# A change to a kernel

A Trainium2 kernel in Tile. Each change is traced through the code before it is run; then its result is given, and at the end why.

## The inputs

From the reference program:

~~~python
D_MODEL = 2048
BATCH = 1
SEQ = 256
DEPTH = 1
D_MIX = D_MODEL
D_SSM = D_MIX // 2
D_ATTN = D_MIX - D_SSM
HEAD_DIM = 64
N_HEADS = D_ATTN // HEAD_DIM
SSM_GROUP = 16
N_SSM_GROUPS = D_SSM // SSM_GROUP
SSM_STATE = 64
DILATIONS = ((128, 1), (512, 4), (2048, 16))
D_FF = ((8 * D_MODEL // 3 + 127) // 128) * 128
DT_MIN = 0.001
DT_MAX = 0.1
EPS = 1e-6
NEG_INF = -1e30
_first_inputs = first_inputs
_narrow_inputs = first_inputs
GRID_W = 64
CTX_LEN = 256
NH_A = 8
DK_A = 128
DV_A = 256
QK_A = NH_A * DK_A
V_A = NH_A * DV_A
CONV_W = 3
CHUNK = 64
M_INIT = -1e30
NH_B = 16
NKV_B = 4
HD_B = 128
Q_B = NH_B * HD_B
KV_B = NKV_B * HD_B
ROT_HALF = HD_B // 2
ROPE_THETA = 10000.0
Q_BLOCK = 128
ALPHA = (2 * DEPTH) ** 0.25
BETA = (8 * DEPTH) ** -0.25
KV_WIDTHS = (2 * QK_A, V_A, 4 * NH_A, KV_B, KV_B)
N_KV = 2 * QK_A + V_A + 4 * NH_A + 2 * KV_B
OUT_WIDTHS = (V_A, V_A, Q_B, Q_B, 2 * D_MODEL)
N_IN = N_KV + 2 * V_A + 2 * Q_B + 2 * D_MODEL
_drawn_inputs = setup_inputs
def setup_inputs(seed=0):
    out = dict(first_inputs(seed))
    for name, value in second_inputs(seed + 1).items():
        if name != "x":
            out[name + "_2"] = value
    return out
def setup_inputs(seed=0):
    import zlib
    import numpy as np
    out = dict(_drawn_inputs(seed))
    spreads = {}
    factors = {}
    for name, (base, spread) in spreads.items():
        noise = np.random.default_rng([zlib.crc32(name.encode()), seed]).standard_normal(out[name].shape)
        drawn = base * np.exp(spread * noise) if base else spread * noise
        out[name] = __import__('jax').numpy.asarray(drawn.astype(out[name].dtype))
    for name, factor in factors.items():
        out[name] = (out[name] * factor).astype(out[name].dtype)
    return out
~~~

## The kernel

This version passes the check below. Parts that the changes do not touch are left out, as marked.

~~~python
import math
from itertools import chain
import numpy as np
from concourse import mybir
import concourse.bass as bass
import concourse.tile as tile
F32 = mybir.dt.float32
F32R = mybir.dt.float32r
I32 = mybir.dt.int32
AF = mybir.ActivationFunctionType
OP = mybir.AluOpType
AX = mybir.AxisListType
PSUM = bass.MemoryType.PSUM
DRAM = bass.MemoryType.DRAM
P = 128
D = 2048
T = 256
FF = 5504
EPS = 1e-6
class Nul:
    def __getattr__(self, name):
        return self
    def __call__(self, *a, **k):
        return self
    def __getitem__(self, i):
        return self
    def __enter__(self):
        return self
    def __exit__(self, *a):
        return False
class Parts(tuple):
    pass
class Stream:
# ... lines 34 to 39 stand in the diff
        for key in plan or []:
            if key not in self.off:
                name, k0, nk, n0, w = key
                self.off[key] = at.get(name, 0)
                at[name] = at.get(name, 0) + P * nk * w
        self.units = []
        for p, (name, k0, nk, n0, w) in enumerate(plan or []):
            step = self.step(w)
            for u in range(0, nk, step):
                self.units.append((p, u, min(step, nk - u), w))
        self.asked, self.cur = [], 0
        self.nd = self.nh = self.ns = 0
        self.raw, self.parts = {}, {}
    @staticmethod
    def step(w):
        return 4 if w <= 256 else 2
    def ask(self, key):
        if self.plan is None:
            self.asked.append(key)
        else:
            assert self.plan[len(self.asked)] == key, (key, self.plan[len(self.asked)])
            self.asked.append(key)
    def load(self, upto):
        K = self.K
# ... lines 64 to 70 stand in the diff
            self.raw[self.nd] = r
            self.nd += 1
    def round(self, upto):
        K = self.K
# ... lines 75 to 81 stand in the diff
            K.nc.scalar.activation(hi[:, :nu * w], raw, AF.Copy)
            self.parts[self.nh] = hi, raw, nu * w
            self.nh += 1
    def split(self, upto):
        K = self.K
        while self.ns < min(upto, len(self.units)):
            hi, raw, n = self.parts[self.ns]
            lo = K.wpool.tile([P, 1024], F32R, tag="wlo", name="wlo", bufs=self.LO + 1)
            K.nc.vector.tensor_sub(lo[:, :n], raw, hi[:, :n].bitcast(F32))
            self.parts[self.ns] = hi, lo
            self.ns += 1
    def unit(self):
        if self.plan is None:
            return Nul(), Nul()
        i = self.cur
        self.cur += 1
        self.round(i + 1 + min(self.HI, i + 1))
        self.split(i + 1 + min(self.LO, i + 1))
        return self.parts.pop(i)
class Core:
    def __init__(self, nc, tc, a, plan):
        self.nc, self.tc, self.a = nc, tc, a
        self.dry = plan is None
        self.stream = Stream(self, plan)
        self.now = 0
        self.later = []
        self.side = []
        self.load = 0.0
        self.share = 1350.0
    def pools(self, ctx):
        tp = lambda **k: ctx.enter_context(self.tc.tile_pool(**k))
        self.raw = tp(name="raw", bufs=Stream.RAW)
        self.wpool = tp(name="wpool", bufs=1)
        self.big = tp(name="big", bufs=10)
        self.mid = tp(name="mid", bufs=10)
        self.con = tp(name="con", bufs=1)
        self.sm = tp(name="sm", bufs=4)
        self.accp = tp(name="accp", bufs=2, space=PSUM)
        self.tps = tp(name="tps", bufs=4, space=PSUM)
        self.dram = tp(name="scr", bufs=1, space=DRAM)
    def b8(self, name, shape=(P, 2048), dt=F32):
        return self.big.tile(list(shape), dt, tag="b8", name=name)
    def m4(self, name, shape=(P, 1024), dt=F32):
        return self.mid.tile(list(shape), dt, tag="m4", name=name)
    def t1(self, name, shape=(P, 256), dt=F32):
        return self.sm.tile(list(shape), dt, tag="t1", name=name, bufs=6)
    def t2(self, name, shape=(P, 514), dt=F32):
        return self.sm.tile(list(shape), dt, tag="t2", name=name, bufs=3)
    def s(self, name, shape, dt=F32, bufs=4):
        return self.sm.tile(list(shape), dt, tag=name, name=name, bufs=bufs)
    def c(self, name, shape, dt=F32):
        return self.con.tile(list(shape), dt, tag=name, name=name)
    def ps(self, name="tp", shape=(P, 512)):
        return self.tps.tile(list(shape), F32, tag="tp", name=name)
    def defer(self, ticks, fn):
        self.later.append([self.now + ticks, fn])
    def spawn(self, gen, first=False):
        task = [self.now, gen, False]
        self.side.insert(0 if first else len(self.side), task)
        return task
    def step(self, task):
        try:
            r = next(task[1])
        except StopIteration:
            task[2] = True
            self.side.remove(task)
            return 0.0
        cost, lag = r if isinstance(r, tuple) else (r, 0)
        task[0] = self.now + lag
        return cost
    def tick(self):
        self.now += 1
        due = [l for l in self.later if l[0] <= self.now]
        self.later = [l for l in self.later if l[0] > self.now]
        for _, fn in due:
            fn()
        self.load = max(0.0, self.load - self.share)
        for task in list(self.side):
            while not task[2] and task[0] <= self.now and self.load < self.share:
                self.load += self.step(task)
    def flush(self):
        while self.later:
            l = min(self.later, key=lambda l: l[0])
            self.later.remove(l)
            l[1]()
    def finish(self, *tasks):
        while not all(task[2] for task in tasks):
            self.now += 1
            for task in tasks:
                if not task[2]:
                    self.step(task)
    def gemm(self, form, name, kts, n0, w, xT, evac, early=False):
        nc = self.nc
# ... lines 175 to 181 stand in the diff
                hi, lo = self.stream.unit()
                for j in range(min(step, len(ks) - u0)):
                    xh, xl = xT[ks[u0 + j]]
                    first, last = i == 0, i == nK - 1
                    wh, wl = hi[:, j * w:(j + 1) * w], lo[:, j * w:(j + 1) * w]
                    if form == "B":
                        for t in range(2):
                            ts = slice(t * 128, t * 128 + 128)
                            o = acc[:, t, :w]
                            nc.tensor.matmul(o, xh[:, ts], wh, start=first, stop=False)
                            nc.tensor.matmul(o, xh[:, ts], wl, start=False, stop=False)
                            nc.tensor.matmul(o, xl[:, ts], wh, start=False, stop=last)
                    else:
                        for n in range(w // 128):
                            ns = slice(n * 128, n * 128 + 128)
                            o = acc[:, n // 2, n % 2 * 256:n % 2 * 256 + 256]
                            sk = dict(skip_group_check=True)
                            nc.tensor.matmul(o, wh[:, ns], xh, start=first and n % 2 == 0, stop=False, **sk)
                            nc.tensor.matmul(o, wh[:, ns], xl, start=False, stop=False, **sk)
                            nc.tensor.matmul(o, wl[:, ns], xh, start=False, stop=last, **sk)
                    i += 1
                self.tick()
        evac(acc)
    def gemm_apart(self, name, kts, n0, w, xT, evac, mid, at):
        nc = self.nc
        acc = self.accp.tile([P, 2, 512], F32, tag="acc", name="acc")
        ops = []
        for i in range(0, len(kts), 4):
            ks = kts[i:i + 4]
            self.stream.ask((name, ks[0], len(ks), n0, w))
            for u0 in range(0, len(ks), 4):
                hi, lo = self.stream.unit()
                for j in range(4):
                    ws = slice(j * w, j * w + w)
                    xh, xl = xT[ks[u0 + j]]
                    ops += [(xh, hi[:, ws]), (xh, lo[:, ws]), (xl, hi[:, ws])]
        for t in range(2):
            for i, (x, z) in enumerate(ops):
                if t and i == at:
                    mid()
                nc.tensor.matmul(acc[:, t, :w], x[:, t * 128:t * 128 + 128], z, start=i == 0, stop=i == len(ops) - 1)
            evac(acc, t)
    def new_xT(self, n=16, name="xT"):
        out = {}
        for k0 in range(0, n, 8):
            h = self.b8(name + "h", (P, 8, 256), F32R)
            l = self.b8(name + "l", (P, 8, 256), F32R)
            for k in range(min(8, n - k0)):
                out[k0 + k] = Parts((h[:, k, :], l[:, k, :]))
                out[k0 + k].two = tuple(z[:, k:min(k + 2, 8), :] for z in (h, l))
        return out
    def to_xT(self, src, kts, xT, gain=None):
        nc = self.nc
        for i in range(0, len(kts), 2):
            pair = kts[i:i + 2]
            p = self.ps("tr")
            for j, kt in enumerate(pair):
                for t in range(2):
                    o = j * 256 + t * 128
                    nc.tensor.transpose(p[:, o:o + 128], src(kt, t), self.ident[:])
# ... lines 242 to 270 left out
class Norm:
    def __init__(self, K, name, n):
        self.K, self.name = K, name
        self.ss = K.s(name + "ss", (P, 2, n), bufs=1)
# ... lines 275 to 277 left out
    def mean(self, width):
        K, v = self.K, self.K.nc.vector
        m = K.s(self.name + "ms", (P, 2), bufs=1)
# ... lines 281 to 284 left out
        K, m = self.K, self.mean(width)
        return K.rsqrt(m[:], (P, 2), self.name + "r")
def ffn(K, w, xT, rstd, h, finished, before_last=None):
# ... lines 288 to 293 left out
    def gate_up(b):
        start, width = blocks[b]
        G[b] = K.new_xT(8, "gT")
        for c0, cw in chunks(width):
# ... lines 298 to 307 left out
            K.gemm("B", w + "_w_gate", kx, n0, cw, xT, ev_gate, early=w == "ffn1" and n0 == 0)
            K.gemm("B", w + "_w_up", kx, n0, cw, xT, ev_up)
            ks = [c0 // 128 + k for k in range(cw // 128)]
            def turn(g=g, ks=ks, c0=c0, Gb=G[b]):
                K.to_xT(lambda kt, t: g[:, t, kt * 128 - c0:kt * 128 - c0 + 128], ks, Gb)
            K.defer(2, turn)
    def down(b):
        k0, nk = blocks[b][0] // 128, blocks[b][1] // 128
        for i, (n0, nw) in enumerate(chunks(D)):
# ... lines 317 to 322 left out
            K.gemm("B", w + "_w_down", [k0 + k for k in range(nk)], n0, nw, {k0 + k: G[b][k] for k in range(nk)}, ev)
# ... lines 324 to 338 left out
def exp_exact(K, x, shape, name, out):
    v = K.nc.vector
    n, r, p = (K.s(name + q, shape, bufs=1) for q in "nrp")
    i = K.s(name + "i", shape, I32, bufs=1)
# ... lines 343 to 352 left out
def ssm_prep(K):
# ... lines 354 to 365 left out
    K.mag = K.c("mag", sh)
    K.turn = K.c("turn", sh)
# ... lines 368 to 401 left out
    K.cfold = o
    x, y = K.m4("cx"), K.m4("cy")
    r3 = lambda z: z[:].rearrange("p (j o) -> p j o", j=32)
    b3 = lambda z: z[:, :, None].to_broadcast([P, 32, 32])
    v.tensor_tensor(r3(x), r3(cre), b3(fr), op=OP.mult)
    v.tensor_tensor(r3(y), r3(cim), b3(fi), op=OP.mult)
# ... lines 408 to 410 left out
    v.tensor_tensor(r3(cre), r3(cre), b3(fi), op=OP.mult)
    v.tensor_tensor(r3(cim), r3(cim), b3(fr), op=OP.mult)
# ... lines 413 to 415 left out
    K.steps = K.t1("steps")
    nc.gpsimd.dma_start(K.steps[:], a["steps"])
    K.rot = K.dram.tile([16, P, 1024], F32, name="rot")
# ... lines 419 to 440 left out
    K.cs = K.c("cs", (P, 2, 16))
# ... lines 442 to 445 left out
    K.modT = K.c("modT", (P, 2, 2, 16))
    K.gate = K.dram.tile([1, D], F32, name="gate")
def mod_rows(K, rows, thirds):
    nc, v, a = K.nc, K.nc.vector, K.a
    for third in thirds:
        for half in range(2):
# ... lines 452 to 472 left out
            for row in rows:
                acc = accs[row]
                if third < 2:
                    out = K.modT[:, row, third, half * 8:half * 8 + 8]
                    for q in range(0, 8, 4):
                        p = K.ps("mp", (P, 4, P))
                        for b in range(4):
                            nc.tensor.transpose(p[:, b], acc[:, (q + b) * 128:(q + b) * 128 + 128], K.ident[:])
# ... lines 481 to 492 left out
def layer_stats(K, x, name):
    v = K.nc.vector
    st = K.s(name + "st", (P, 4, 6), bufs=2)
    mv = K.s(name + "mv", (P, 2), bufs=2)
    e = K.s(name + "e", (P, 1), bufs=2)
# ... lines 498 to 504 left out
    K.cnorm = K.dram.tile([2, P, D], F32, name="cnorm")
# ... lines 506 to 514 left out
def token_row(K, r, name):
    nc = K.nc
    p = K.ps("row")
    for t in range(2):
        nc.tensor.transpose(p[:, t * 128:t * 128 + 128], r[:, t:t + 1].to_broadcast([P, P]), K.ident[:])
    row = K.s(name, (P, 256), bufs=1)
    nc.vector.tensor_copy(row[:], p[:, :256])
    return row
class TokenSquares:
    def __init__(self, K, name):
        self.K, self.name = K, name
        self.sum = None
    def add(self, x):
        K = self.K
# ... lines 529 to 534 left out
    def done(self, width):
        K, nc = self.K, self.K.nc
# ... lines 537 to 539 left out
        m = K.s(self.name + "ms", (P, 2), bufs=1)
        nc.vector.tensor_scalar(m[:], p[:, 0:2], 1.0 / width, EPS, op0=OP.mult, op1=OP.add)
        return K.rsqrt(m[:], (P, 2), self.name + "r")
def ssm_states(K, uT):
# ... lines 544 to 568 left out
    for jp in range(16):
# ... lines 570 to 579 left out
        for j in range(2):
            b = bs[j]
            v.tensor_tensor(w[:, :, j], b[:], c[:, j][:, None, :].to_broadcast([P, 2, 256]), op=OP.mult)
            v.tensor_tensor(t[:, :, j], b[:], e[:, j][:, None, :].to_broadcast([P, 2, 256]), op=OP.mult)
# ... lines 584 to 587 left out
        for ri in range(2):
            for j in range(2):
                m = K.mag[:, 2 * jp + j:2 * jp + j + 1].to_broadcast([P, 256])
# ... lines 591 to 618 left out
def attend1(K, qT, kT, vt, mix, sq):
# ... lines 620 to 640 left out
    def turn(kt, e):
# ... lines 642 to 644 left out
        for i in range(3):
            o = slice(i * 128, i * 128 + 128)
            nc.tensor.transpose(p[:, o], S[kt][:, e, o], K.ident[:])
# ... lines 648 to 679 left out
def conv(K, acc, kts, y, scale):
    nc, v = K.nc, K.nc.vector
    for n, kt in enumerate(kts):
# ... lines 683 to 693 left out
def ctx_columns(K, xT):
    nc, v = K.nc, K.nc.vector
    kx = list(range(16))
    K.ck = K.dram.tile([2, P, 1024], F32, name="ck")
    K.cv = K.dram.tile([2, P, 2048], F32, name="cv")
    K.cb = K.dram.tile([2, P, 1056], F32, name="cb")
    tasks = []
    for i in range(2):
        def after(acc, i=i):
# ... lines 703 to 706 left out
            for t in range(2):
                p = K.ps("ckp")
                for n in range(4):
                    nc.tensor.transpose(p[:, n * 128:n * 128 + 128], y[:, n, t * 128:t * 128 + 128], K.ident[:])
# ... lines 711 to 723 left out
    for n0 in range(0, 2048, 512):
        K.gemm("B", "w_in_2", kx, 2048 + n0, 512, xT, keep(K.cv, n0, 512))
    for n0, w in ((0, 288), (288, 256)):
# ... lines 727 to 735 left out
    K.gemm("B", "w_in_2", list(range(16)), 4096 + 544, 512, xT, ev)
def ctx_again(K, xT):
    nc, v = K.nc, K.nc.vector
    for q in range(4):
        x = K.m4("ca", (P, 4, 256))
        nc.sync.dma_start(x[:], K.cuT[:, 4 * q:4 * q + 4, :])
        if q % 2 == 0:
            xT.update({4 * q + k: z for k, z in K.new_xT(8, "cT").items()})
        yield 0, 2
        for k in range(4):
            hi, lo = xT[4 * q + k]
            nc.scalar.activation(hi, x[:, k], AF.Copy)
            v.tensor_sub(lo, x[:, k], hi.bitcast(F32))
        yield 1300
def next_norm(K, h, gain, name, xT, R, spill=None):
    N = Norm(K, name, 4)
    def fin(i):
        c = slice(i * 512, i * 512 + 512)
        for t in range(2):
            N.add(t, i, h[t][:, c])
            if spill is not None:
                K.nc.gpsimd.dma_start(spill[t, :, c], h[t][:, c])
        if i == 0:
            xT.update(K.new_xT())
        src = lambda kt, t: h[t][:, kt * 128:kt * 128 + 128]
        K.defer(2, lambda: K.to_xT(src, [4 * i + q for q in range(4)], xT, gain=gain))
        if i == 3:
            R[name] = N.done(D)
    return fin
def constants(K):
    nc, a = K.nc, K.a
    K.ident = K.c("ident", (P, P))
    nc.sync.dma_start(K.ident[:], a["ident"])
    g = K.c("gains", (P, 3, 16))
    nc.gpsimd.dma_start(g[:], a["gains"])
    K.gain = lambda i: (lambda kt: g[:, i, kt:kt + 1])
def constants1(K):
    nc, a = K.nc, K.a
    yield 0, 6
    for name, shape in (("ones", (P, 1)), ("mask1", (P, 384)), ("halfpi", (P, 1)), ("ssd", (P, 8)), ("glub", (P, 8)),
                        ("gain_ssm", (P, 8)), ("gain_attn", (P, 8)), ("convw", (P, 4, 16))):
        t = K.c(name, shape)
        nc.gpsimd.dma_start(t[:], a[name])
        setattr(K, name, t)
def block1(K):
    nc, v, a = K.nc, K.nc.vector, K.a
    kx = list(range(16))
    h = [K.b8(f"h{t}") for t in range(2)]
    constants(K)
    for n in range(4):
        for t in range(2):
# ... lines 787 to 793 stand in the diff
    if not K.dry:
        K.stream.round(1)
        K.stream.split(1)
    xT = K.new_xT()
    N = Norm(K, "n1", 4)
    src = lambda kt, t: h[t][:, kt * 128:kt * 128 + 128]
    R = {}
    for n in range(4):
        turn = lambda n=n: K.to_xT(src, [4 * n + i for i in range(4)], xT, gain=K.gain(0))
        if n:
            K.defer(2 * n - 1, turn)
        else:
            turn()
        for t in range(2):
            K.defer(2 * n + 1, lambda n=n, t=t: N.add(t, n, h[t][:, n * 512:n * 512 + 512]))
    K.defer(8, lambda: R.update(n1=N.done(D)))
    K.share = 1060.0
    early = [K.spawn(chain(constants1(K), mod_vectors(K), ctx_norm(K), ssm_prep(K), mod_rows(K, (0, 1), (0, 1))))]
    K.hspill = K.dram.tile([2, P, D], F32, name="hspill")
    xT2 = {}
    ffn(K, "ffn1", xT, lambda: R["n1"], h, next_norm(K, h, K.gain(1), "n2", xT2, R, K.hspill))
    K.finish(*early)
    K.share = 1600.0
    r2 = R["n2"]
    K.defer(5, lambda: R.update(rb=token_row(K, r2, "rb")))
    uT, qT, kT = (K.b8(n, (P, 8, 256)) for n in ("uT", "qT", "kT"))
    vt = K.b8("vt", (P, 2, 1024))
    def keepT(dst, i):
        def ev(acc):
            for q in range(2):
                o = dst[:, 4 * i + 2 * q:4 * i + 2 * q + 2, :]
                v.tensor_tensor(o, acc[:, q].rearrange("p (a b) -> p a b", a=2), R["rb"][:, None, :].to_broadcast([P, 2, 256]),
                                op=OP.mult)
        return ev
    for dst, n0 in ((uT, 3072), (qT, 0), (kT, 1024)):
        for i in range(2):
            K.gemm("T", "w_in", kx, n0 + 512 * i, 512, xT2, keepT(dst, i))
        if dst is uT:
            ssm = K.spawn(ssm_states(K, uT))
    cT = {}
    K.cuT = K.dram.tile([P, 16, 256], F32, name="cuT")
    def ctx_load(z):
        x = K.m4("cu", (P, 2, 512))
        for t in range(2):
            nc.gpsimd.dma_start(x[:, t], K.cnorm[t, :, z * 512:z * 512 + 512])
        return x
    def ctx_turn(x, k0):
        p = K.ps("tr")
        for j in range(2):
            for t in range(2):
                o = j * 256 + t * 128
                nc.tensor.transpose(p[:, o:o + 128], x[:, t, (k0 % 4 + j) * 128:(k0 % 4 + j) * 128 + 128], K.ident[:])
# ... lines 846 to 915 left out
    for i, n0 in enumerate(range(0, D, 512)):
# ... lines 917 to 921 left out
def affine(K, p, kt, row, dst):
    hi, lo = dst[kt].two
    x = K.t2("aff", (P, 2, 256))
# ... lines 925 to 932 left out
def log_sigmoid(K, x, sh, out):
    v = K.nc.vector
    y, t, p = (K.s("ls" + q, sh, bufs=1) for q in "ytp")
# ... lines 936 to 948 left out
def gate_rows(K, raw, m0):
    nc, v = K.nc, K.nc.vector
    g = K.s("gg", (P, 2, 32), bufs=1)
    v.tensor_tensor(g[:], raw, K.bif[:, None, :].to_broadcast([P, 2, 32]), op=OP.add)
    g5 = g[:].rearrange("p t (d k h) -> p t d k h", d=2, k=2)
    f, lf = K.s("gf", (P, 2, 2, 8), bufs=1), K.s("glf", (P, 2, 2, 8), bufs=1)
    ig = K.s("gi", (P, 2, 2, 8), bufs=1)
# ... lines 956 to 963 left out
    for src, dst in ((lf, rows[0]), (ig, rows[1])):
        for d in range(2):
            p = K.ps("gp")
            for t in range(2):
                nc.tensor.transpose(p[0:8, t * 128:t * 128 + 128], src[:, t, d, :], K.ident[:])
# ... lines 969 to 972 left out
    one = K.ones[0:8, 0:1].to_broadcast([8, 256])
    for d in range(2):
        x = (lambda z: z[:, 0, :]) if d == 0 else (lambda z: z[:, 1, ::-1])
        v.tensor_tensor_scan(x(b), one, x(rows[0]), 0.0, op0=OP.mult, op1=OP.add)
        v.tensor_sub(a[:, d, :], a[:, d, :], b[:, d, :])
        v.tensor_tensor_scan(x(M), one, x(a), -3e38, op0=OP.mult, op1=OP.max)
        if m0 is not None:
            v.tensor_scalar(M[:, d, :], M[:, d, :], m0[:, d:d + 1], None, op0=OP.max)
    K.gr = b, a, M
    yield 3500
def rows_to_cols(K, rows, name):
    nc = K.nc
    out = K.s(name, (P, 2, 2, 8), bufs=1)
    p = K.ps("rc")
    for t in range(2):
        for d in range(2):
            o = (t * 2 + d) * 8
            nc.tensor.transpose(p[:, o:o + 8], rows[:, d, t * 128:t * 128 + 128], K.ident[0:8, 0:8])
    nc.vector.tensor_copy(out[:].rearrange("p t d h -> p (t d h)"), p[:, :32])
    return out
def ctx_post(K):
    nc, v = K.nc, K.nc.vector
    raw = K.s("craw", (P, 2, 32), bufs=1)
    for t in range(2):
        nc.gpsimd.dma_start(raw[:, t], K.cb[t, :, 0:32])
    yield 0, 2
    yield from gate_rows(K, raw[:], None)
    b, a, M = K.gr
    K.m0 = K.c("m0", (8, 2))
    nx = K.s("cnx", (8, 2), bufs=1)
    w = K.t2("cw", (8, 2, 256))
    for d, end in ((0, 255), (1, 0)):
        v.tensor_add(K.m0[:, d:d + 1], b[:, d, end:end + 1], M[:, d, end:end + 1])
        v.tensor_scalar(nx[:, d:d + 1], M[:, d, end:end + 1], -1.0, None, op0=OP.mult)
        nc.scalar.activation(w[:, d], a[:, d], AF.Exp, bias=nx[:, d:d + 1])
    yield 400, 2
    wT = rows_to_cols(K, w, "cwT")
    K.m0c = K.c("m0c", (P, 2, 8))
    p = K.ps("m0p")
    for d in range(2):
        nc.tensor.matmul(p[:, d * 8:d * 8 + 8], K.m0[:, d:d + 1].to_broadcast([8, P]), K.ident[0:8, 0:8], start=True, stop=True)
    v.tensor_copy(K.m0c[:].rearrange("p d h -> p (d h)"), p[:, :16])
    K.C0 = K.dram.tile([8, P, 2, 257], F32, name="C0")
    for h in range(8):
        if h % 4 == 0:
            k = K.m4("cpk", (P, 2, 512))
            kh, kl = (K.m4(n, (P, 2, 512), F32R) for n in ("cpkh", "cpkl"))
            for t in range(2):
                nc.gpsimd.dma_start(k[:, t], K.ck[t, :, h * 128:h * 128 + 512])
        x = K.m4("cpv", (P, 2, 258))
# ... lines 1023 to 1029 stand in the diff
            v.tensor_sub(kl[:], k[:], kh[:].bitcast(F32))
            yield 1100
        for d in range(2):
            yh, yl = (K.t2(n, (P, 2, 258), F32R) for n in ("cph", "cpl"))
            for t in range(2):
                nc.scalar.activation(yh[:, t], x[:, t], AF.Copy, scale=wT[:, t, d, h:h + 1])
            yield 0, 1
            for t in range(2):
                v.scalar_tensor_tensor(yl[:, t], x[:, t], wT[:, t, d, h:h + 1], yh[:, t].bitcast(F32), op0=OP.mult,
                                       op1=OP.subtract)
            yield 800, 2
            p = K.ps("cp")
            hs = slice(h % 4 * 128, h % 4 * 128 + 128)
            for t in range(2):
                for i, (l, r) in enumerate(((kh, yh), (kh, yl), (kl, yh))):
                    nc.tensor.matmul(p[:, :258], l[:, t, hs], r[:, t], start=t + i == 0, stop=t + i == 3)
            o = K.t2("cpo", (P, 257))
            nc.scalar.activation(o[:], p[:, :257], AF.Copy)
            nc.gpsimd.dma_start(K.C0[h, :, d, :], o[:])
            yield 100
    kb = K.m4("ckb", (P, 2, 512))
    for t in range(2):
        nc.gpsimd.dma_start(kb[:, t], K.cb[t, :, 32:544])
    K.kbT = K.dram.tile([P, 4, 256], F32, name="kbT")
    out = K.m4("ckbT", (P, 4, 256))
    yield 0, 2
    yield from key_norm(K, kb, None, out, 0)
    nc.gpsimd.dma_start(K.kbT[:], out[:])
def head_rms(K, x, name):
    nc, v = K.nc, K.nc.vector
    sq = K.m4("hsq", (P, 2, 512))
    nc.scalar.activation(sq[:], x[:], AF.Square)
    ss = K.s(name + "ss", (P, 8))
    v.tensor_reduce(ss[:], sq[:].rearrange("p t (h e) -> p (t h) e", h=4), axis=AX.X, op=OP.add)
    v.tensor_scalar(ss[:], ss[:], 1.0 / 128, EPS, op0=OP.mult, op1=OP.add)
    return K.rsqrt(ss[:], (P, 8), name)
def rope(K, x, cs, out):
    v = K.nc.vector
    tmp = K.m4("rt", (P, 2, 512))
    for t in range(2):
        b4 = lambda z: z[:, t][:, None, :].to_broadcast([P, 4, 128])
        h4 = lambda z: z[:, t].rearrange("p (h e) -> p h e", h=4)
        v.tensor_tensor(h4(out), h4(x), b4(cs[0]), op=OP.mult)
        y = x[:, t].rearrange("p (h b s e) -> p h b s e", h=4, b=2, s=2)
        z = tmp[:, t].rearrange("p (h b s e) -> p h b s e", h=4, b=2, s=2)
        w = cs[1][:, t].rearrange("p (b s e) -> p b s e", b=2, s=2)
        for s in range(2):
            for b in range(2):
                v.tensor_tensor(z[:, :, b, s], y[:, :, b, 1 - s], w[:, b, s][:, None, :].to_broadcast([P, 4, 32]), op=OP.mult)
    v.tensor_add(out[:], out[:], tmp[:])
def key_norm(K, x, cs, outT, n0):
# ... lines 1081 to 1084 left out
    if cs is None:
        v.tensor_tensor(y[:].rearrange("p t (h e) -> p (t h) e", h=4), x[:].rearrange("p t (h e) -> p (t h) e", h=4),
                        K.knw[:, None, :].to_broadcast([P, 8, 128]), op=OP.mult)
# ... lines 1088 to 1090 left out
    v.tensor_tensor(y3, y3, r[:, :, None].to_broadcast([P, 8, 128]), op=OP.mult)
    yield 3500, 2
    for hp in range(2):
        p = K.ps("kt")
        for j in range(2):
            for t in range(2):
                o = j * 256 + t * 128
                h = 2 * hp + j
                nc.tensor.transpose(p[:, o:o + 128], y[:, t, h * 128:h * 128 + 128], K.ident[:])
        nc.scalar.activation(outT[:, 2 * hp:2 * hp + 2, n0:n0 + 256], p[:].rearrange("p (h t) -> p h t", h=2), AF.Copy)
    yield 0
def query_prep(K, c, x, qT):
# ... lines 1103 to 1105 left out
    r3 = r[:].rearrange("p (t h) -> p t h", t=2)
    v.tensor_scalar(K.qs[:, 0, :, 4 * c:4 * c + 4], r3, s, None, op0=OP.mult)
    v.tensor_scalar(K.qs[:, 1, :, 4 * c:4 * c + 4], r3, -s, None, op0=OP.mult)
# ... lines 1109 to 1112 left out
    for hp in range(2):
        p = K.ps("qt")
        for j in range(2):
            for t in range(2):
                o = j * 256 + t * 128
                h = 2 * hp + j
                nc.tensor.transpose(p[:, o:o + 128], y[:, t, h * 128:h * 128 + 128], K.ident[:])
# ... lines 1120 to 1122 left out
def attend2(K, lane, lanes, qT, kT, va):
    nc, v = K.nc, K.nc.vector
    def parts(x, hi, lo):
        nc.scalar.activation(hi, x, AF.Copy)
        v.tensor_sub(lo, x, hi.bitcast(F32))
    for g in range(lane, 4, lanes):
        O = K.m4("o2", (P, 2, 512))
        kk = K.m4("k2", (P, 2, 512), F32R)
        parts(kT[:, g, :], kk[:, 0], kk[:, 1])
        yield 700
        for hh in range(4):
            h = 4 * g + hh
            Pm = K.m4("P2", (P, 2, 512))
            mx, den = K.s("mx2", (P, 2)), K.s("den2", (P, 2))
            qh, ql = (K.t1(n, (P, 256), F32R) for n in ("q2h", "q2l"))
            parts(qT[h // 8][:, h % 8, :], qh[:], ql[:])
            yield 350, 2
            for t in range(2):
                p = K.ps("s2")
                for i, (l, r) in enumerate(((qh, 0), (qh, 1), (ql, 0))):
                    nc.tensor.matmul(p[:], l[:, t * 128:t * 128 + 128], kk[:, r], start=i == 0, stop=i == 2)
                v.tensor_reduce(mx[:, t:t + 1], p[:], axis=AX.X, op=OP.max)
                v.tensor_mul(mx[:, t:t + 1], mx[:, t:t + 1], K.qs[:, 1, t, h:h + 1])
                nc.scalar.activation(Pm[:, t], p[:], AF.Exp, bias=mx[:, t:t + 1], scale=K.qs[:, 0, t, h:h + 1],
                                     accum_out=den[:, t:t + 1])
                yield 700
            yield 0, 2
            v.reciprocal(den[:], den[:])
            PT = K.m4("PT2", (P, 2, 512))
            for t in range(2):
                p = K.ps("pt2")
                for s in range(4):
                    nc.tensor.transpose(p[:, s * 128:s * 128 + 128], Pm[:, t, s * 128:s * 128 + 128], K.ident[:])
                if t:
                    nc.scalar.activation(PT[:, t], p[:], AF.Copy)
                else:
                    v.tensor_copy(PT[:, t], p[:])
                yield 350
            yield 0, 2
            for t in range(2):
                p = K.ps("o2p")
                for s in range(4):
                    nc.tensor.matmul(p[:, :128], PT[:, t, s * 128:s * 128 + 128], va[:, s, g * 128:g * 128 + 128],
                                     start=s == 0, stop=s == 3)
                v.tensor_scalar(O[:, t, hh * 128:hh * 128 + 128], p[:, :128], den[:, t:t + 1], None, op0=OP.mult)
                yield 250
        for t in range(2):
            nc.gpsimd.dma_start(K.o2[t, :, g * 512:g * 512 + 512], O[:, t])
def mlstm_gates(K, raw):
    nc, v = K.nc, K.nc.vector
    yield from gate_rows(K, raw, K.m0)
    b, a, M = K.gr
    aT = rows_to_cols(K, a, "aT")
# ... lines 1176 to 1187 stand in the diff
    yield 100
def mlstm(K, qT, kT):
    nc, v = K.nc, K.nc.vector
    nM, aT, emT = K.mg
    PARTS = ((0, 0, 256), (256, 128, 128)), ((0, 0, 128), (128, 0, 256))
    def fetch(h):
        if h >= 8:
            return None
        x = K.m4("mvc", (P, 4, 257))
        nc.gpsimd.memset(x[:, 0:2, 256:257], 1.0)
        for t in range(2):
            nc.gpsimd.dma_start(x[:, t, 0:256], K.mv[t, :, h * 256:h * 256 + 256])
        nc.gpsimd.dma_start(x[:, 2:4], K.C0[h])
        return x
# ... lines 1202 to 1210 stand in the diff
            nc.scalar.activation(W[:, d], W[:, d], AF.Exp)
            for s, (o, t0, n) in enumerate(PARTS[d]):
                od = o + 128 * s - t0
                blk = W[:, d, od:od + 128]
                f = 1 - 2 * d
                nc.gpsimd.affine_select(out=blk, in_=blk, pattern=[[f, 128]], base=0, channel_multiplier=-f,
                                        compare_op=OP.is_ge, fill=0.0)
            nc.scalar.activation(qi[:, d], m[:, d], AF.Exp, bias=K.m0c[:, d, h:h + 1])
            v.tensor_mul(qi[:, d], qi[:, d], qT[:, h, :])
            yield 900, 1
        p = K.ps("mS", (P, 2, 256))
        for s in range(2):
            nc.tensor.matmul(p[:, s], kT[:, h, s * 128:s * 128 + 128], qT[:, h, :], start=s == 0, stop=True,
                             skip_group_check=True)
        for d in range(2):
            for s, (o, t0, n) in enumerate(PARTS[d]):
                v.tensor_tensor(W[:, d, o:o + n], W[:, d, o:o + n], p[:, s, t0:t0 + n], op=OP.mult)
        yield 1050
        hold.append((W, qi))
    def rest(h, W, qi, x):
        H = K.t2("mH", (P, 2, 256))
        for d in range(2):
            for t in range(2):
                p = K.ps("mN")
                if d == 0:
                    ls = [(W[:, 0, t * 128:t * 128 + 128], 0)] + ([(W[:, 0, 256:384], 1)] if t else [])
                else:
                    ls = ([(W[:, 1, 0:128], 0)] if t == 0 else []) + [(W[:, 1, 128 + t * 128:256 + t * 128], 1)]
                ls.append((qi[:, d, t * 128:t * 128 + 128], 2 + d))
                for i, (l, r) in enumerate(ls):
                    nc.tensor.matmul(p[:, :257], l, x[:, r], start=i == 0, stop=i == len(ls) - 1)
                dn, da = K.s("mdn", (P, 1)), K.s("mda", (P, 1))
                v.tensor_copy(dn[:], p[:, 256:257])
                v.scalar_tensor_tensor(da[:], dn[:], -1.0, dn[:], op0=OP.mult, op1=OP.max)
                v.tensor_tensor(da[:], da[:], emT[:, t, d, h:h + 1], op=OP.max)
                v.reciprocal(da[:], da[:])
                if d == 0:
                    v.tensor_scalar(H[:, t], p[:, :256], da[:], None, op0=OP.mult)
                else:
                    v.scalar_tensor_tensor(H[:, t], p[:, :256], da[:], H[:, t], op0=OP.mult, op1=OP.add)
                yield 650
        ss = K.s("mss", (P, 2))
        for t in range(2):
            j = K.t1("mj")
            nc.scalar.activation(j[:], H[:, t], AF.Square, accum_out=ss[:, t:t + 1])
        yield 0, 2
        v.tensor_scalar(ss[:], ss[:], 1.0 / 256, EPS, op0=OP.mult, op1=OP.add)
        r = K.rsqrt(ss[:], (P, 2), "mr")
        for t in range(2):
            v.tensor_scalar(H[:, t], H[:, t], r[:, t:t + 1], None, op0=OP.mult)
            nc.gpsimd.dma_start(K.hn[t, :, h * 256:h * 256 + 256], H[:, t])
# ... lines 1262 to 1279 left out
    K.qs = K.c("qs", (P, 2, 2, 16))
def rope_tables(K):
    nc, a = K.nc, K.a
    tab = K.m4("rtab", (P, 4, 2, P))
    K.ropeq, K.ropek = (tab[:, 0], tab[:, 1]), (tab[:, 2], tab[:, 3])
    g = K.t2("rw", (P, 4, P))
# ... lines 1286 to 1292 left out
    for i in range(4):
        nc.vector.tensor_tensor(tab[:, i], tab[:, i], g[:, i][:, None, :].to_broadcast([P, 2, P]), op=OP.mult)
# ... lines 1295 to 1300 left out
def block2(K, h, R):
# ... lines 1302 to 1307 left out
    def normed(q):
        for k0 in (4 * q, 4 * q + 2):
            p = K.ps("tr")
            for j in range(2):
                for t in range(2):
                    o = j * 256 + t * 128
                    nc.tensor.transpose(p[:, o:o + 128], z[q][:, t, (k0 % 4 + j) * 128:(k0 % 4 + j) * 128 + 128], K.ident[:])
# ... lines 1315 to 1341 left out
    for (n0, w), ev in (((0, 288), ev_a), ((288, 256), ev_b), ((544, 512), ev_c)):
# ... lines 1343 to 1349 left out
    K.o2 = K.dram.tile([2, P, D], F32, name="o2")
    K.share = 1500.0
# ... lines 1352 to 1365 left out
    K.mv = K.dram.tile([2, P, D], F32, name="mv")
    for n0 in range(0, D, 512):
# ... lines 1368 to 1375 left out
    K.hn = K.dram.tile([2, P, D], F32, name="hn")
    ml = [K.spawn(mlstm(K, mq, mk))]
    def turned(dst, n0, y, gain=None):
        ks = [n0 // 128 + k for k in range(4)]
        if ks[0] % 8 == 0:
            dst.update({ks[0] + k: x for k, x in K.new_xT(8, "wT").items()})
        K.to_xT(lambda kt, t: y[:, t, kt * 128 - n0:kt * 128 - n0 + 128], ks, dst, gain=gain)
    ybT = {}
    for n0 in range(0, D, 512):
# ... lines 1385 to 1397 left out
    K.mb = K.dram.tile([2, P, D], F32, name="mb")
    for n0 in range(0, D, 512):
# ... lines 1400 to 1410 left out
    for i, n0 in enumerate(range(0, D, 512)):
# ... lines 1412 to 1417 left out
    for n0 in range(0, D, 512):
# ... lines 1419 to 1436 left out
    nc.gpsimd.dma_start(gate[:], K.gate[0:1, :].to_broadcast([P, D]))
    v.tensor_scalar(gate[:], gate[:], 0.25, None, op0=OP.mult)
    mT = {}
    for i, n0 in enumerate(range(0, D, 512)):
# ... lines 1441 to 1456 left out
    nc.gpsimd.dma_start(lnw[:], a["ln_w"].to_broadcast([P, D]))
    nc.gpsimd.dma_start(x5[0:3, :], a["ln_w"].to_broadcast([3, D]))
    nc.gpsimd.dma_start(x5[3:5, :], a["ln_b"].to_broadcast([2, D]))
    m5 = K.s("om5", (5, 2), bufs=1)
    v.tensor_add(m5[:, 0:1], K.ident[0:5, 1:2], K.ident[0:5, 4:5])
# ... lines 1462 to 1467 left out
    co = K.s("oco", (P, 2, 5), bufs=1)
# ... lines 1469 to 1475 left out
            v.bn_stats(st[:, t, b // 256], r[t][:, b:b + 256])
    def weigh(t, n0, w):
        nc.gpsimd.tensor_mul(r[t][:, n0:n0 + w], r[t][:, n0:n0 + w], lnw[:, n0:n0 + w])
    for n0, w in chunks(1536) + [(1536, 256)]:
        def ev(acc):
            for t in range(2):
                ev_part(acc, t, n0, w)
            for t in range(2):
                weigh(t, n0, w)
        K.gemm("B", "w_out_2", kx, n0, w, mT, ev)
    q, L = {}, {}
    def stats(acc, t):
        ev_part(acc, t, 1792, 256)
        weigh(t, 1792, 256)
        mv = K.s("omv", (P, 2), bufs=2)
        e, y = K.s("oe", (P, 1), bufs=2), K.s("oqy", (P, 1), bufs=2)
        i, m = K.s("oqi", (P, 1), I32, bufs=2), K.s("oqt", (P, 1), bufs=2)
        v.bn_aggr(mv[:], st[:, t].rearrange("p a b -> p (a b)"))
        v.tensor_scalar(e[:], mv[:, 1:2], EPS, None, op0=OP.add)
        v.tensor_scalar(i[:], e[:].bitcast(I32), 1, None, op0=OP.logical_shift_right)
        v.tensor_scalar(y[:].bitcast(I32), i[:], -1.0, float(0x5f3759df), op0=OP.mult, op1=OP.add)
        v.tensor_scalar(e[:], e[:], -0.5, None, op0=OP.mult)
        for _ in range(3):
            v.scalar_tensor_tensor(m[:], y[:], e[:], y[:], op0=OP.mult, op1=OP.mult)
            v.scalar_tensor_tensor(y[:], m[:], 1.5, y[:], op0=OP.add, op1=OP.mult)
        q[t] = y
        v.scalar_tensor_tensor(m[:], mv[:, 0:1], -1.0, y[:], op0=OP.mult, op1=OP.mult)
        v.tensor_copy(co[:, t, 0:2].bitcast(F32R), m[:].to_broadcast([P, 2]))
        v.tensor_sub(co[:, t, 2:3], m[:], co[:, t, 0:1])
    def turn(t):
        p = K.ps("co")
        nc.tensor.transpose(p[0:5, :128], co[:, t], K.ident[:])
        L[t] = K.t1("oL", (5, 128), F32R)
        v.tensor_copy(L[t][:], p[0:5, :128])
    K.gemm_apart("w_out_2", kx, 1792, 256, mT, stats, lambda: turn(0), 42)
    zs = [K.m4("oz", (P, 512)) for _ in range(4)]
    for i, z in enumerate(zs):
        nc.scalar.activation(z[:], r[0][:, i * 512:i * 512 + 512], AF.Copy, scale=q[0][:])
    def finish_0(i):
        c = slice(i * 512, i * 512 + 512)
        p = K.ps("fo")
        nc.tensor.matmul(p[:], L[0][:], wb[:, c], start=True, stop=False)
        nc.tensor.matmul(p[:], K.ident[:], zs[i][:], start=False, stop=True)
        nc.scalar.activation(r[0][:, c], p[:], AF.Copy)
        nc.sync.dma_start(a["out"][0:128, c], r[0][:, c])
    for i in range(3):
        finish_0(i)
    turn(1)
    for n0, w in chunks(D):
        c = slice(n0, n0 + w)
        p = K.ps("fo")
# ... lines 1527 to 1534 stand in the diff
    K.x1 = K.dram.tile([2, P, D], F32, name="x1")
    g = [K.m4("gfin") for _ in range(2)]
    for i in range(2):
        nc.gpsimd.dma_start(g[i][:], K.a["g_final"][:, i * 1024:i * 1024 + 1024].to_broadcast([P, 1024]))
    st = K.s("fst", (P, 2, 4, 6), bufs=1)
    def fin(i):
        c = slice(i * 512, i * 512 + 512)
        for t in range(2):
            N.add(t, i, h[t][:, c])
            v.tensor_mul(h[t][:, c], h[t][:, c], g[i // 2][:, i % 2 * 512:i % 2 * 512 + 512])
            v.bn_stats(st[:, t, i], h[t][:, c])
            nc.gpsimd.dma_start(K.x1[t, :, c], h[t][:, c])
        if i == 3:
            ms = N.mean(D)
            e = K.s("fe", (P, 2), bufs=1)
            mvs = K.s("fmv", (P, 2, 2), bufs=1)
            for t in range(2):
                v.bn_aggr(mvs[:, t], st[:, t].rearrange("p a b -> p (a b)"))
            v.scalar_tensor_tensor(e[:], ms[:], EPS, mvs[:, :, 1], op0=OP.mult, op1=OP.add)
            q = K.rsqrt(e[:], (P, 2), "fq")
            R["ms"], R["y"] = ms, h
            R["mr"] = [(mvs[:, t, 0:1], q[:, t:t + 1]) for t in range(2)]
    return fin
def program(K):
    from contextlib import ExitStack
    with ExitStack() as ctx:
        K.pools(ctx)
        ctx.enter_context(K.tc.manual_schedule())
        h, xT3, R = block1(K)
        K.share = 1100.0
        post = K.spawn(chain(ctx_post(K), mod_rows(K, (0,), (2,))))
        constants2(K)
        R["cT"] = {}
        def before_last():
            K.finish(post)
            again.append(K.spawn(ctx_again(K, R["cT"])))
            R["tabs"] = [K.spawn(rope_tables(K))]
        again = []
        R["tabs"] = []
        ffn(K, "ffn2", xT3, lambda: R["n3"], h, last_norm(K, h, R), before_last)
        K.finish(*again)
        block2(K, h, R)
        K.flush()
def cols(g,n): return np.ascontiguousarray(np.asarray(g).reshape(n,128).T)
def pack(plan,W):
    out={}; seen=set()
    for key in plan:
        if key in seen: continue
        seen.add(key); n,k0,nk,n0,w=key
        out.setdefault(n,[]).append(W[n][k0*128:(k0+nk)*128,n0:n0+w].reshape(nk,128,w).transpose(1,0,2).reshape(-1))
    return {"w_"+n:np.concatenate(v) for n,v in out.items()}
def small(I):
    f=np.float32
    a={"x":I["x"][0],"ctx":I["ctx_2"][0]}
    a["ident"]=np.eye(128,dtype=f); a["ones"]=np.ones((128,1),f)
# ... lines 1590 to 1638 left out
def kernel(**inputs):
    import concourse.bacc as bacc
    from concourse.bass_utils import run_bass_kernel_spmd
    I = {k: np.asarray(v) for k, v in inputs.items()}
    dry = Core(Nul(), Nul(), Nul(), None)
    program(dry)
    plan = dry.stream.asked
# ... lines 1646 to 1656 left out
~~~

## The check

Each version is built for the chip and then run in the instruction-level simulator with its race detector on. The run must end, and the outputs must be finite and agree with the reference within bounds. A version can fail by a data race, a semaphore race, a deadlock, NaN or inf, wrong values, a read of memory that it has not written, or a refusal by the build. The simulator fills memory that was never written with NaN and refuses most reads of bytes that still belong to an earlier tile. Tile gives a tile its slot at its first write; tiles of one tag take their slots in the order in which the code first writes them, while other ready work may be reordered; a deadlock over slots is found when the kernel is built. The race detector takes semaphore waits and drains, with what follows from them, as order. Queue order serves between TensorE's matmuls and transposes, except in the row-tile case below; on another engine it does not order a compute instruction's write after an earlier compute instruction's read, whatever the distance. It also counts as data races, when nothing orders them, two engines on one PSUM bank and 32-partition quadrant, reads included; two matmuls from different row tiles of one tiling mode into one bank and quadrant; and two Pool instructions in which different Q7 cores both read or both write the same 16 partitions, the cores being counted from each operand's start partition. A wait on an engine's compute instruction covers its earlier compute instructions. Most reads of SBUF or PSUM bytes last written under another tensor's name are refused, padding included.

## Change 1, to the kernel above

~~~diff
--- before.py
+++ after.py
@@ -34,6 +34,7 @@
     RAW = 3
     HI = 4
     LO = 3
+    EARLY = 7
     def __init__(self, K, plan):
         self.K, self.plan = K, plan
         self.off, at = {}, {}
@@ -64,7 +65,8 @@
         while self.nd < min(upto, len(self.plan)):
             key = self.plan[self.nd]
             name, k0, nk, n0, w = key
-            r = K.raw.tile([P, 2048], F32, tag="raw", name="raw")
+            r = K.m4("raw") if self.nd < self.EARLY else K.raw.tile([P, 2048], F32, tag="raw", name="raw")
+            assert self.nd >= self.EARLY or nk * w <= 1024
             src = K.a["w_" + name]
             ap = bass.AP(tensor=src.tensor, offset=src.offset + self.off[key], ap=[[nk * w, P], [1, nk * w]])
             K.nc.sync.dma_start(r[:, :nk * w], ap)
@@ -75,7 +77,7 @@
         while self.nh < min(upto, len(self.units)):
             p, u, nu, w = self.units[self.nh]
             if u == 0:
-                self.load(p + self.RAW)
+                self.load(max(p + self.RAW, min(p + 6, self.EARLY + self.RAW)))
                 self.raw.pop(p - 2, None)
             raw = self.raw[p][:, u * w:u * w + nu * w]
             hi = K.wpool.tile([P, 1024], F32R, tag="whi", name="whi", bufs=self.HI + 1)
@@ -175,7 +177,7 @@
         acc = self.accp.tile([P, 2, 512], F32, tag="acc", name="acc")
         i, nK = 0, len(kts)
         while i < nK:
-            ks = kts[i:i + (2 if early and i < 4 else 4)]
+            ks = kts[i:i + (2 if early else 4)]
             self.stream.ask((name, ks[0], len(ks), n0, w))
             step = self.stream.step(w)
             for u0 in range(0, len(ks), step):
@@ -787,7 +789,7 @@
             c = slice(n * 512, n * 512 + 512)
             nc.sync.dma_start(h[t][:, c], a["x"][t * 128:t * 128 + 128, c])
         if n < 3 and not K.dry:
-            K.stream.load((2, 3, 3)[n])
+            K.stream.load((2, 4, 6)[n])
     warm = K.s("warm", (P, 1), bufs=1)
     v.memset(warm[:], 0.0)
     nc.scalar.activation(warm[:], warm[:], AF.Copy)
@@ -1023,7 +1025,7 @@
         nc.gpsimd.memset(x[:, :, 256:258], 1.0)
         for t in range(2):
             nc.gpsimd.dma_start(x[:, t, 0:256], K.cv[t, :, h * 256:h * 256 + 256])
-        yield 0, 2
+        yield 0, 4
         if h % 4 == 0:
             nc.scalar.activation(kh[:], k[:], AF.Copy)
             yield 0, 1
@@ -1176,12 +1178,17 @@
     w = K.t2("mrow", (8, 2, 256))
     v.scalar_tensor_tensor(w[:], b, -1.0, M, op0=OP.mult, op1=OP.subtract)
     nc.scalar.activation(w[:], w[:], AF.Exp)
-    nM = K.m4("negM", (8, 2, 512), F32R)
-    r3 = lambda i: nM[:, i].rearrange("p (d t) -> p d t", d=2)
+    nM = K.m4("negM", (40, 512), F32R)
+    zero = K.s("zero40", (40, 1), bufs=1)
+    nc.gpsimd.memset(zero[:], 0.0)
+    v.tensor_copy(nM[:], zero[:].to_broadcast([40, 512]))
+    r3 = lambda i: nM[32 * i:32 * i + 8].rearrange("p (d t) -> p d t", d=2)
     v.tensor_scalar(r3(0), M, -1.0, None, op0=OP.mult)
     v.scalar_tensor_tensor(r3(1), M, -1.0, r3(0).bitcast(F32), op0=OP.mult, op1=OP.subtract)
-    K.pick = K.c("pick", (8, 8), F32R)
-    v.tensor_copy(K.pick[:], K.ident[0:8, 0:8])
+    K.pick = K.c("pick", (40, 8), F32R)
+    v.tensor_copy(K.pick[:], zero[:].to_broadcast([40, 8]))
+    for i in range(2):
+        v.tensor_copy(K.pick[32 * i:32 * i + 8], K.ident[0:8, 0:8])
     yield 1900, 3
     emT = rows_to_cols(K, w, "emT")
     K.mg = nM, aT, emT
@@ -1202,9 +1209,8 @@
     def scores(h):
         W, qi = K.m4("mW", (P, 2, 384)), K.t2("mqi", (P, 2, 256))
         m = K.ps("mM", (P, 2, 256))
-        sel = K.pick[:, h:h + 1].to_broadcast([8, P])
-        for i in range(2):
-            nc.tensor.matmul(m[:].rearrange("p d t -> p (d t)"), sel, nM[:, i], start=i == 0, stop=i == 1)
+        sel = K.pick[:, h:h + 1].to_broadcast([40, P])
+        nc.tensor.matmul(m[:].rearrange("p d t -> p (d t)"), sel, nM[:], start=True, stop=True)
         for d in range(2):
             for s, (o, t0, n) in enumerate(PARTS[d]):
                 v.tensor_scalar(W[:, d, o:o + n], m[:, d, t0:t0 + n], aT[:, s, d, h:h + 1], 0.0, op0=OP.add, op1=OP.min)
@@ -1527,8 +1533,7 @@
         nc.tensor.matmul(p[:], L[1][:], wb[:, c], start=True, stop=True)
         v.scalar_tensor_tensor(r[1][:, c], r[1][:, c], q[1][:], p[:], op0=OP.mult, op1=OP.add)
         nc.sync.dma_start(a["out"][128:256, c], r[1][:, c])
-        if n0 == 512:
-            finish_0(3)
+    finish_0(3)
 def last_norm(K, h, R):
     nc, v = K.nc, K.nc.vector
     N = Norm(K, "n4", 4)
~~~

### Trace

1. The hunks in order.
   - `EARLY = 7` is a new class constant.
   - `load`: stream keys 0..6 take an `m4` slot (pool `mid`, 10 buffers) instead of a `raw` slot (3 buffers), with an assert on `nk * w`.
   - `round`: the prefetch depth becomes `max(p + 3, min(p + 6, 10))`.
   - `gemm`: `early` cuts the whole gemm into 2-k keys.
   - `block1`: the preloads are 2, 4, 6.
   - `ctx_post`: a lag goes from 2 to 4.
   - `mlstm_gates`: `nM` becomes (40, 512), `pick` becomes (40, 8), and `zero40` is new.
   - `scores`: one 40-row matmul replaces two 8-row matmuls into `mM`.
   - Tail: `finish_0(3)` moves after the loop.

2. Key sizes. With `early`, the gate gemm at `n0 == 0` asks 16/2 = 8 keys, `nk = 2`. A width of at most 512 gives `nk * w` of at most 1024. Keys 0..6 therefore satisfy the assert and fit `[P, 1024]`. `step(384) = 2` makes each of these keys one unit, so units 0..7 are keys 0..7. `off` is built from the plan, and `pack` concatenates per weight name in the same order with the same `nk, w`. The offsets therefore follow the finer cut. The dry run asks the same keys, since `early` does not depend on the plan. Consistent.

3. Prefetch run by hand. `block1` loads through 2, 4, 6, so keys 0..5 sit in six fresh `m4` slots. `round(1)` at p=0 asks `max(3, min(6, 10)) = 6`, nothing new. p=1 asks 7 (key 6, the seventh `m4` slot), p=2 asks 8 (key 7, first `raw` slot), p=3 key 8, p=4 key 9. At p=5, 6 and 7 the bound is 10, nothing new. p=8 asks 11: key 10 needs the slot of key 7.
   Is key 7's last reader emitted so late that the DMA hangs? Unit call i=4 does `round(9)`, which covers unit 8 (p=8), and then `split(8)`, which emits unit 7's subtract. The SP DMA waits for a DVE subtract that depends only on key 7's data, on `hi` and on a `wlo` slot freed by earlier matmuls. Nothing between the two needs key 10. From there, key p+2 displaces key p-1. No cycle.

4. `raw.pop(p - 2)`: could a unit still need the popped entry? At p all units of p-1 and earlier have been rounded, and `self.parts` holds the slice until `split`. The pop only drops a Python reference.

5. Slots of `m4` in the first ticks. Could a side tile take a slot whose raw reader is emitted later on the same engine queue? The unit calls give i=0: `round(2)`, `split(2)`; i=1: 4, 4; i=2: 6, 6; i=3: 8, 7. After four units every one of keys 0..6 has had both its ScalarE read and its DVE read emitted. `constants1` begins with `yield 0, 6`, so the side chain's later `m4` tiles, such as `cx`, come after that lag. The deferred `N.add` calls run from tick 1, two per odd tick. Their body is left out. One `m4` tile each would still make 7 + 2 = 9 of 10 at tick 1, and by tick 3 units 0..5 are split. Every wait then points back to emitted code.

6. Bytes of an early raw tile. The DMA writes `r[:, :nk * w]`, and `raw[p][:, u * w:...]` reads exactly `nu * w` columns with u=0. Key 7 in a 2048-column `raw` tile writes and reads 768. No unwritten column is read. No pool grows.

7. The `ctx_post` lag. `yield 0, 4` moves only when the generator resumes, with `x`, `k`, `kh`, `kl` held two ticks longer, eight times. Could that leave `post` unfinished where its results are needed? `before_last` calls `K.finish(post)`, which steps the task regardless of lag. The DMA of `x` precedes its readers by Tile's semaphores, not by ticks. Four live tiles, plus the two `gfin` tiles once `last_norm` has run and the `sg` and `g` of `ffn`, remain below ten.

8. `nM` and its writers. `zero40` is memset on GpSimd in SBUF over 40 partitions; `v.tensor_copy(nM[:], zero[:].to_broadcast([40, 512]))` writes all rows from partition 0. `r3(0)` then writes rows 0..7 and `r3(1)` rows 32..39. Each slice `[8, 512]` rearranges to `[8, 2, 256]`, matching `M`. 2048 B per partition fits the 4096 B slot (in fact at least 4112 B, since `mvc` has the same tag).
   Are the partition starts legal? They are 0 and 32, both quadrant starts. In `r3(1)` the two SBUF tensor inputs, `M` and `r3(0)`, start in quadrant 0 if `M`'s tile starts there (its allocation is left out, but it also feeds `r3(0)` and is an 8-row operand); only the output lies in quadrant 1. The Trainium skill's Vector page puts the hang on two SBUF inputs in different quadrants and tracks output quadrant separately, so an output shifted to another quadrant is only a held instruction. The copy from `ident[0:8, 0:8]` to `pick[32:40]` has one input. These writes overlap on one engine, and Tile traces write-after-write.

9. `pick`. All 40 rows by 8 columns are zeroed, then identities go to rows 0..7 and 32..39. Every producer writes F32R, so both matmul operands are rounded at the source. Rows 8..31 are zero in both operands, so they add 0 * 0 and no NaN.

10. The matmul. `sel` is `[40, 128]`, `nM[:]` is `[40, 512]`, output `[128, 512]` fp32, one 2 KiB bank. The sum is nM[h] + nM[32 + h] = hi + lo, the same as the former pair accumulated. `start=True, stop=True` clears the bank's bits and overwrites, with nothing accumulating afterwards. Both operands start at partition 0, and the tensor engine page takes the row tile from that start. No second row tile writes `mM`. The readers, `tensor_scalar` on DVE and `activation` on ScalarE, remain behind this matmul and are serialized per bank by Tile.

11. `finish_0(3)`. After the loop it reads `L[0]`, `wb[:, 1536:2048]` and `zs[3]`, and writes `r[0][:, 1536:2048]` and output rows 0..127. The loop touches only `r[1]` and rows 128..255 in the printed lines. `L` uses a six-slot tag with no further `t1` allocation shown; `zs` holds four `m4` slots with no newer claimant in the printed lines. Its PSUM tile rotates through the four `tp` slots. The output columns are still all written.

12. Weighing. No fault was followed to a failure. The riskiest new access is the 40-row read of `nM` and `pick`, closed by the two full zero copies before the partial writes. Next is the `m4` sharing by early raws, closed by `split` reaching seven units by call i=3. The remaining doubt rests in left-out lines of `Norm.add` and in the builder's view of the 40-row F32R operands. The forecast is a pass.

Verdict before the run: it passes the check (chance of passing: 86 in 100).

### Result

The version passed the check. It also gave the right result on a Trainium2 chip.

## Why change 1 passed

A near version deadlocked:

~~~text
DeadlockException: Deadlock detected!
Tile raw_21374 (needed by I-21375, InstDMACopy from kernel.py::72) is waiting for a slot of tag 'raw' (without tag= or offset=, a tile's tag is its name) of pool 'raw' (bufs=3); all of that tag's slots are held by raw_21188, raw_21237, raw_21315.
Tile mH_21363 (needed by I-21373, InstTensorScalarPtr from kernel.py::1254) is waiting for a slot of tag 't2' of pool 'sm' (bufs=3); all of that tag's slots are held by mqi_21065, mqi_21296, negM_19045.
Tile mN_21417 (needed by I-21418, InstMatmult from kernel.py::1247) is waiting for a slot of tag 'tp' of pool 'tps' (bufs=4); all of that tag's slots are held by mN_21364, mN_21406, tr_21392, tr_21399.
[cut]
~~~

From that version to this one:

~~~diff
--- before.py
+++ after.py
@@ -1179,5 +1179,5 @@
     v.scalar_tensor_tensor(w[:], b, -1.0, M, op0=OP.mult, op1=OP.subtract)
     nc.scalar.activation(w[:], w[:], AF.Exp)
-    nM = K.t2("negM", (40, 512), F32R)
+    nM = K.m4("negM", (40, 512), F32R)
     zero = K.s("zero40", (40, 1), bufs=1)
     nc.gpsimd.memset(zero[:], 0.0)
~~~

`nM` lives through the whole `mlstm`: `scores(h)` reads it for each of eight heads, so its slot frees only after the last. It is `K.m4("negM", (40, 512), F32R)`, in a tag of ten buffers.

The near version wrote `K.t2(...)`, a tag of three. In the message the `t2` slots are held by two `mqi` tiles and `negM`, while `mH` waits. `scores` puts `(W, qi)` in `hold`, so the two `mqi` are likely of the head in `rest` and a head ahead. `rest` takes `H` from `t2` and first writes it at `d == 0`; the `mqi` it uses must last until the matmuls of `d == 1`, which come after. With `negM` in the third slot, none of the three frees before `mH` gets one, and the build refuses. The wait for `mN` is part of this: the `d == 1` matmuls need a `tp` slot, and one of the four is held by `mN_21364`, which the blocked first write of `mH` reads; the wait for `raw` likely follows from this.

The rule, that a tag's slots must not all be held by tiles whose release needs the waiting one, is inferred: the message names only the waiting tile and the holders. In `m4` the 2048 B tile leaves `t2` for two `mqi` and one `mH`. The version ran clean in the simulator and gave the right result on the chip. The near version had no program, so nothing of it reached a chip.

The trace in hindsight. No single step decided it: steps 8 to 10 carried the new `nM`, and of its slot step 8 tested only the size ("2048 B per partition fits the 4096 B slot"), not the life over eight heads. Step 12 ranked the zero copies and the early raws above the slot that the near version shows to be decisive.

False: step 6, "No pool grows". `K.s("zero40", (40, 1), bufs=1)` adds a new tag to pool `sm`, 4 B of data per partition before padding. Also false: step 7, that `x`, `k`, `kh`, `kl` are held two ticks longer "eight times". That is so of `x` only: `k` is last read at `h % 4 == 0`, and `kh` and `kl` are first written there, after the lag. Its four live tiles remain an upper bound.

Recounted and right: the prefetch bounds 6, 7, 8, 9, 10 in step 3 and the split counts 2, 4, 6, 7 in step 5.

Steps 2 (widths from `chunks`), 5 (`N.add`) and 8 (the tile of `M`) rested on left-out lines. The result settles the doubts about `N.add` and the builder's view of 40-row F32R operands.

To carry over. When a tile is reshaped or moved between tags and is read by every trip of a later pipelined loop, count it as one slot held for the whole loop and check that the loop's tiles of that tag still fit beside it.
